# A change to a kernel

A Trainium2 kernel in raw Bass. Each change is traced through the code before it is run; then its result is given, and at the end why.

## The inputs

From the reference program:

~~~python
D_MODEL = 1024
BATCH = 1
SEQ = 2048
DEPTH = 1
CHUNK = 64
N_META = 16
PREFIX_LEN = 128
HEAD_DIM = 64
A_HEADS = 8
A_KV_HEADS = 2
A_GROUP = A_HEADS // A_KV_HEADS
WINDOW = 128
WINDOW_CHUNKS = WINDOW // CHUNK
B_HEADS = 8
Q_BLOCK = 128
D_MIX = (A_HEADS + B_HEADS) * HEAD_DIM
N_BUCKETS = 32
MAX_DISTANCE = 128
N_GROUPS = 4
EXPERTS_PER_GROUP = 8
N_EXPERTS = N_GROUPS * EXPERTS_PER_GROUP
TOP_K_IN_GROUP = 2
D_EXPERT = 512
MOE_BLOCK = 128
LN_EPS = 1e-5
DN_ALPHA = (2 * DEPTH) ** 0.25
DN_BETA = (8 * DEPTH) ** -0.25
N_IN = 2 * A_HEADS * 0 + A_HEADS * HEAD_DIM + 2 * A_KV_HEADS * HEAD_DIM + 3 * B_HEADS * HEAD_DIM + B_HEADS
kernel_name = "hybrid_swa_sink_fox_hmoe_block"
_drawn_inputs = setup_inputs
def setup_inputs(seed: int = 0) -> dict:
    key = jax.random.key(seed)
    ks = jax.random.split(key, 24)
    f32 = jnp.float32
    def nrm(k, shape, scale):
        return jax.random.normal(k, shape, f32) * scale
    return {
        'x': nrm(ks[0], (BATCH, SEQ, D_MODEL), 1.0),
        'meta': nrm(ks[1], (N_META, D_MODEL), 1.0),
        'ln_in_g': 1.0 + nrm(ks[2], (D_MODEL,), 0.02),
        'ln_in_b': nrm(ks[3], (D_MODEL,), 0.02),
        'rel_bias': nrm(ks[4], (N_BUCKETS, A_HEADS), 0.5),
        'w_in': nrm(ks[5], (DEPTH, D_MODEL, N_IN), D_MODEL ** -0.5),
        'b_f': jnp.linspace(1.0, 6.0, B_HEADS, dtype=f32)[None, :] + nrm(ks[6], (DEPTH, B_HEADS), 0.1),
        'sinks': nrm(ks[7], (DEPTH, A_HEADS), 0.5),
        'w_o': nrm(ks[8], (DEPTH, D_MIX, D_MODEL), D_MIX ** -0.5 * DN_BETA),
        'ln1_g': 1.0 + nrm(ks[9], (DEPTH, D_MODEL), 0.02),
        'ln1_b': nrm(ks[10], (DEPTH, D_MODEL), 0.02),
        'w_rg': nrm(ks[11], (DEPTH, D_MODEL, N_GROUPS), D_MODEL ** -0.5),
        'b_rg': nrm(ks[12], (DEPTH, N_GROUPS), 0.01),
        'w_re': nrm(ks[13], (DEPTH, D_MODEL, N_EXPERTS), D_MODEL ** -0.5),
        'b_re': nrm(ks[14], (DEPTH, N_EXPERTS), 0.01),
        'w_e_gate': nrm(ks[15], (DEPTH, N_EXPERTS, D_MODEL, D_EXPERT), D_MODEL ** -0.5),
        'w_e_up': nrm(ks[16], (DEPTH, N_EXPERTS, D_MODEL, D_EXPERT), D_MODEL ** -0.5),
        'w_e_down': nrm(ks[17], (DEPTH, N_EXPERTS, D_EXPERT, D_MODEL), D_EXPERT ** -0.5 * DN_BETA),
        'ln2_g': 1.0 + nrm(ks[18], (DEPTH, D_MODEL), 0.02),
        'ln2_b': nrm(ks[19], (DEPTH, D_MODEL), 0.02),
    }
def setup_inputs(seed=0):
    import zlib
    import numpy as np
    out = dict(_drawn_inputs(seed))
    spreads = {}
    factors = {'meta': 8.022,
     'sinks': 64.0,
     'b_rg': 7.108,
     'b_re': 19.711,
     'ln2_g': 8.469,
     'ln2_b': 8.271}
    for name, (base, spread) in spreads.items():
        noise = np.random.default_rng([zlib.crc32(name.encode()), seed]).standard_normal(out[name].shape)
        drawn = base * np.exp(spread * noise) if base else spread * noise
        out[name] = __import__('jax').numpy.asarray(drawn.astype(out[name].dtype))
    for name, factor in factors.items():
        out[name] = (out[name] * factor).astype(out[name].dtype)
    return out
~~~

## The kernel

This version passes the check below. Parts that the changes do not touch are left out, as marked.

~~~python
from contextlib import ExitStack
import concourse.bass as bass
from concourse import mybir
ALU = mybir.AluOpType
ACT = mybir.ActivationFunctionType
AX = mybir.AxisListType
F32 = mybir.dt.float32
F32R = mybir.dt.float32r
I32 = mybir.dt.int32
U32 = mybir.dt.uint32
P = 128
D = 1024
KT = D // P
SEQ = 2048
META = 16
TOK = SEQ + META
TILES = SEQ // P
HD = 64
A_HEADS = 8
A_KV = 2
# ... lines 21 to 32 left out
D_EXPERT = 512
# ... lines 34 to 43 left out
def wait(engine, sem, value):
    if isinstance(value, int) and value <= 0:
        return
    engine.wait_ge(sem, value)
class Space:
    def __init__(self, nc, ctx, phase, sems):
        self.nc, self.ctx, self.phase, self.sems = nc, ctx, phase, sems
        self.cleared = []
        ctx.callback(self.clear)
    def sb(self, name, shape, dt=F32):
        return self.ctx.enter_context(self.nc.sbuf_tensor(f"{self.phase}_{name}", shape, dt))
    def ps(self, name, shape, dt=F32):
        return self.ctx.enter_context(self.nc.psum_tensor(f"{self.phase}_{name}", shape, dt))
    def sem(self, name):
        self.cleared.append(self.nc.alloc_semaphore(name=f"{self.phase}_{name}"))
        return self.cleared[-1]
# ... lines 60 to 67 left out
def phase_project(nc, sems, ident, t, gates):
    with ExitStack() as ctx:
# ... lines 70 to 84 left out
        GW = GROUP_CHUNKS * P
        w_raw = m.sb("w_raw", [P, 2, KT, GW])
        w_hi = m.sb("w_hi", [P, 2, KT, GW], F32R)
        w_lo = m.sb("w_lo", [P, 2, KT, GW], F32R)
# ... lines 89 to 227 left out
        def _(act):
            def weights_high(sb, g):
# ... lines 230 to 235 left out
                nc.scalar.activation(w_hi[:, g % 2], w_raw[:, g % 2], ACT.Copy).then_inc(w_high, 1)
# ... lines 237 to 303 left out
        def _(dve):
            def weights_low(sb, g):
                G = GROUPS * sb + g
                dve.wait_ge(w_high, G + 1)
                nc.vector.tensor_tensor(w_lo[:, g % 2], w_raw[:, g % 2], w_hi[:, g % 2].bitcast(F32),
                                        ALU.subtract).then_inc(w_split, 1)
            def norm(tile, rows):
# ... lines 311 to 315 left out
                nc.vector.scalar_tensor_tensor(out=hrow[0:rows, slot], in0=xt[0:rows, slot],
                                               scalar=nmean[0:rows, slot:slot + 1], in1=gain[0:rows],
                                               op0=ALU.add, op1=ALU.mult).then_inc(normed, 1)
                dve.wait_ge(scaled, n + 1)
                dve.wait_ge(normed, n + 1)
                nc.vector.scalar_tensor_tensor(out=hrow[0:rows, slot], in0=hrow[0:rows, slot],
                                               scalar=rstd[0:rows, slot:slot + 1], in1=shift[0:rows],
                                               op0=ALU.mult, op1=ALU.add).then_inc(h_ready, 1)
            def turn_low(tile, out, high, src):
                dve.wait_ge(hT_high, tile[0] + 1)
                nc.vector.tensor_tensor(out, src, high.bitcast(F32), ALU.subtract).then_inc(hT_split, 1)
# ... lines 327 to 334 left out
            for j in range(4):
# ... lines 336 to 338 left out
                if j == 0:
                    weights_low(0, 0)
                    dve.wait_ge(wf_high, 1)
                    nc.vector.tensor_tensor(wf_lo[:, :, 0:B_HEADS], wf_raw[:], wf_hi[:, :, 0:B_HEADS].bitcast(F32),
                                            ALU.subtract).then_inc(wf_split, 1)
# ... lines 344 to 368 left out
        def _(pe):
# ... lines 370 to 387 left out
            def body(sb, first, last):
# ... lines 389 to 391 left out
                def turn_v(vi, c):
                    pe.wait_ge(chunk_out, CPS * sb + c + 1)
                    wait(pe, v_ready, 5 * sb + vi)
                    for j in range(4):
                        done = nc.tensor.transpose(ps_v[:, j * P:(j + 1) * P], vT[:, vi % 2, j * P:(j + 1) * P], ident[:])
                    done.then_inc(v_turned, 1)
                pe.wait_ge(hT_split, 1 + 4 * (sb + 1))
                for c in range(CPS):
# ... lines 400 to 408 left out
                    if first and (c in meta_chunks or c == CHUNKS):
                        i = meta_chunks.index(c) if c != CHUNKS else 10
                        done = products(ps_meta[:, i * META:(i + 1) * META], whi, wlo, mT_hi[:], mT_lo[:])
                        if c == CHUNKS:
                            done.then_inc(meta_done, 1)
# ... lines 414 to 419 left out
                if first:
# ... lines 421 to 425 left out
                    for i in range(4):
                        done = nc.tensor.transpose(ps_v[0:META, i * P:(i + 1) * P],
                                                   meta_out[:, meta_chunks.index(V_CHUNKS[i + 1])], ident[:])
                    done.then_inc(meta_turned, 1)
# ... lines 430 to 432 left out
    half = N_BUCKETS // 2
# ... lines 434 to 447 left out
def phase_window(nc, sems, ident, t, gates):
    with ExitStack() as ctx:
        m = Space(nc, ctx, "win", sems)
        PREV = META + CHUNK
        SPAN = PREV + P
# ... lines 453 to 466 left out
        tick = m.sb("tick", [1, 8])
# ... lines 468 to 649 left out
        def _(dve):
# ... lines 651 to 660 left out
            nc.vector.tensor_scalar(forget[:], forget[:], b_forget[:], None, ALU.add).then_inc(dstep, 1)
            dve.wait_ge(dstep, 1)
            nc.vector.tensor_scalar(fm[:], forget[:], 0.0, None, ALU.min).then_inc(dstep, 1)
            for kv in range(A_KV):
                dve.wait_ge(k_high, 2 * (kv + 1))
                for (src, dst), (_, high) in zip(windows(kv, k_lo), windows(kv, k_hi)):
                    nc.vector.tensor_tensor(dst, src, high.bitcast(F32), ALU.subtract).then_inc(k_split, 1)
            def queries_low(n, slot, use):
                dve.wait_ge(q_high, n + 1)
                nc.vector.tensor_tensor(q_two[HD:P, slot], q_raw[HD:P, slot], q_two[HD:P, slot].bitcast(F32),
                                        ALU.subtract).then_inc(q_split, 1)
            def add_bias(n, slot, use, half):
                add = bias0 if is_tile(n, 0) else bias
# ... lines 674 to 687 left out
                if half == 1:
                    wait(dve, sink_exp, n - 1)
                    nc.vector.tensor_tensor(gap[:, slot], sink[:], top[:, slot], ALU.subtract).then_inc(gapped, 1)
# ... lines 691 to 694 left out
            def sums(n, slot, use):
                dve.wait_ge(probs, A_HEADS * (n + 1))
                dve.wait_ge(sink_exp, n + 1)
                nc.vector.tensor_tensor(inv[:, slot], total[:, slot], esink[:, slot], ALU.add).then_inc(summed, 1)
# ... lines 699 to 713 left out
            nc.vector.tensor_tensor(forget[:], fa[:], fm[:], ALU.subtract).then_inc(dstep, 1)
            dve.wait_ge(dstep, 3)
            nc.vector.tensor_tensor_scan(fa[:], one[:].to_broadcast([B_HEADS, TOK]), forget[:], 0.0,
                                         ALU.mult, ALU.add).then_inc(dstep, 1)
# ... lines 718 to 739 left out
        def _(pe):
# ... lines 741 to 744 left out
            def scores(n, slot, use):
                pe.wait_ge(q_split, n + 1)
                for h in range(A_HEADS):
# ... lines 748 to 752 left out
                    done = nc.tensor.matmul(out, q_two[:, slot, h], window_of(k_lo, kv, n), start=False, stop=True)
                    if h % 2:
                        done.then_inc(s_done, 1)
            def turn(n, slot, use, i):
# ... lines 757 to 760 left out
                for j, h in enumerate(heads):
                    out = ps_pT[:, i % 2, j * P:(j + 1) * P]
                    if i % 2 == 0:
                        done = nc.tensor.transpose(out[0:PREV], s[:, slot, h, 0:PREV], ident[:])
                    else:
                        done = nc.tensor.transpose(out, s[:, slot, h, PREV:SPAN], ident[:])
                done.then_inc(p_turned, 1)
            def values(n, slot, use, kv):
# ... lines 769 to 773 left out
                cols = slice(kv * HD, (kv + 1) * HD)
# ... lines 775 to 777 left out
            def turn_back(n, slot, use):
                for kv in range(A_KV):
                    pe.wait_ge(oT_out, 2 * n + kv + 1)
                    for j in range(4):
                        done = nc.tensor.transpose(ps_o[kv][:, j * P:(j + 1) * P], oT[:, kv, j * P:(j + 1) * P], ident[:])
                    done.then_inc(o_turned, 1)
# ... lines 784 to 817 left out
def phase_forget(nc, sems, ident, t):
    with ExitStack() as ctx:
# ... lines 820 to 824 left out
        S_BANKS, T_BANKS = 3, 3
        P_SLOTS = 4
        SLOTS = 4
# ... lines 828 to 847 left out
        tick = m.sb("tick", [1, 8 * SLOTS])
# ... lines 849 to 912 left out
        def _(sp):
            def body(pair, last):
                for u in range(2):
                    head = 2 * pair + u
                    row = u * HD + pair * P
                    cols = bass.ds(A_KV * HD + row, HD)
# ... lines 919 to 929 left out
                    sp.dma_start(v_raw[:, 0:TILES], t["v"][0:SEQ, cols].rearrange("(b p) d -> p b d", p=P)
                                 ).then_inc(v_in, 16)
                    sp.dma_start(v_raw[0:META, TILES], t["v"][SEQ:TOK, cols]).then_inc(v_in, 16)
# ... lines 933 to 937 left out
        def _(pool):
# ... lines 939 to 943 left out
            def split_low(pair, u):
                head = 2 * pair + u
                pool.wait_ge(k_high, head + 1)
                nc.gpsimd.tensor_tensor(k_lo[:, u], k_raw[:], k_hi[:, u].bitcast(F32), ALU.subtract).then_inc(k_split, 1)
                pool.wait_ge(k_split, head + 1)
                pool.wait_ge(q_high, head + 1)
                nc.gpsimd.tensor_tensor(q_two[HD:P, u], q_raw[HD:P], q_two[HD:P, u].bitcast(F32),
                                        ALU.subtract).then_inc(q_split, 1)
                pool.wait_ge(q_split, head + 1)
                pool.wait_ge(v_high, head + 1)
                nc.gpsimd.tensor_tensor(v_lo[:, u], v_raw[:], v_hi[:, u].bitcast(F32), ALU.subtract).then_inc(v_split, 1)
# ... lines 955 to 969 left out
        def _(act):
# ... lines 971 to 980 left out
            def exponentials(pair, n, piece, first, width):
# ... lines 982 to 985 left out
                done = nc.scalar.activation(s[:, slot, first:first + width], s[:, slot, first:first + width], ACT.Exp,
                                            bias=ntop[:, slot:slot + 1], accum_out=total[:, n % (2 * SLOTS), piece:piece + 1])
                done.then_inc(probs, 1)
            def probabilities_high(pair, number, blocks):
                act.wait_ge(p_turned, GRS * pair + number + 1)
                wait(act, pv_group, GRS * pair + number + 1 - P_SLOTS)
                cols = slice(0, len(blocks) * P)
                nc.scalar.activation(pT_hi[:, number % P_SLOTS, cols], ps_pT[number % T_BANKS][:, cols],
# ... lines 994 to 1001 left out
            def body(pair, last):
                for x, _ in steps():
# ... lines 1004 to 1010 left out
                    for work, *which in interleaved(exps, high):
                        work(pair, *which)
                        if work is probabilities_high:
                            copy_output(pair, which[0] - COPY)
# ... lines 1015 to 1023 left out
        def _(dve):
            def add_bias(pair, n, number, key, width):
# ... lines 1026 to 1036 left out
                nc.vector.memset(tick[:, 8 * slot + c:8 * slot + c + 1], 0.0)
                nc.vector.tensor_tensor_reduce(out=s[:, slot, key:key + width], in0=ps_s[number % S_BANKS][:, 0:width],
                                               in1=ncum[:, u, key:key + width], scale=1.0, scalar=10 * MASK,
                                               op0=ALU.add, op1=ALU.max, accum_out=mx[:, slot, c:c + 1]
# ... lines 1041 to 1045 left out
            def probabilities_low(pair, number, blocks):
                dve.wait_ge(pT_high, GRS * pair + number + 1)
                slot, cols = number % P_SLOTS, slice(0, len(blocks) * P)
                nc.vector.tensor_tensor(pT_lo[:, slot, cols], ps_pT[number % T_BANKS][:, cols],
                                        pT_hi[:, slot, cols].bitcast(F32),
                                        ALU.subtract).then_inc(pT_split, 1)
            def outputs_of(pair, number):
# ... lines 1053 to 1058 left out
                nc.vector.tensor_reduce(inv[:, slot:slot + 1], total[:, n % (2 * SLOTS), 0:len(pieces(n))],
                                        AX.X, ALU.add).then_inc(summed, 1)
# ... lines 1061 to 1083 left out
        def _(pe):
            def scores(pair, n, number, key, width):
# ... lines 1086 to 1095 left out
                done = nc.tensor.matmul(bank[:, 0:width], q, k_lo[:, u, key:key + width], start=False,
                                        stop=masked >= key + width)
                if masked < key + width:
                    done = nc.tensor.matmul(bank[:, masked - key:width], ident_r[:],
                                            future_r[:, masked - P * i:key + width - P * i], start=False, stop=True)
                done.then_inc(s_done, 1)
            def turn(pair, n, number, blocks):
# ... lines 1103 to 1105 left out
                for j, (_, key, width) in enumerate(blocks):
                    done = nc.tensor.transpose(ps_pT[number % T_BANKS][0:width, j * P:(j + 1) * P],
                                               s[:, n % SLOTS, key:key + width], ident[:])
                done.then_inc(p_turned, 1)
            def values(pair, number):
# ... lines 1111 to 1119 left out
                for j, (b, _, width) in enumerate(blocks):
# ... lines 1121 to 1125 left out
                    done = nc.tensor.matmul(out, v_lo[0:width, u, b], high, start=False, stop=b == i + 1)
                done.then_inc(pv_group, 1)
# ... lines 1128 to 1148 left out
def phase_mix(nc, sems, ident, t, logits):
    with ExitStack() as ctx:
        m = Space(nc, ctx, "mix", sems)
        NR = N_GROUPS + N_EXPERTS
        gain = m.sb("gain", [P, D])
        shift = m.sb("shift", [P, D])
        w_raw = m.sb("w_raw", [P, 2, D])
        w_hi = m.sb("w_hi", [P, KT, D], F32R)
        w_lo = m.sb("w_lo", [P, KT, D], F32R)
# ... lines 1158 to 1215 left out
        def _(sp):
# ... lines 1217 to 1227 left out
            for k in range(KT):
                wait(sp, w_split, k - 1)
                sp.dma_start(w_raw[:, k % 2], t["w_o"][0, k * P:(k + 1) * P, :]).then_inc(w_in[k % 2], 16)
# ... lines 1231 to 1241 left out
        def _(act):
            for k in range(KT):
                act.wait_ge(w_in[k % 2], 16 * (k // 2 + 1))
                nc.scalar.activation(w_hi[:, k], w_raw[:, k % 2], ACT.Copy).then_inc(w_high, 1)
# ... lines 1246 to 1276 left out
        def _(dve):
            for k in range(KT):
                dve.wait_ge(w_high, k + 1)
                nc.vector.tensor_tensor(w_lo[:, k], w_raw[:, k % 2], w_hi[:, k].bitcast(F32), ALU.subtract).then_inc(w_split, 1)
            def turned_low(n, slot, use):
                dve.wait_ge(oT_high, n + 1)
                nc.vector.tensor_tensor(oT_lo[:, slot], ps_oT[:], oT_hi[:, slot].bitcast(F32), ALU.subtract).then_inc(oT_split, 1)
            def residual(n, slot, use):
                dve.wait_ge(h_in[slot], 16 * (use + 1))
                dve.wait_ge(mixed, n + 1)
                nc.vector.scalar_tensor_tensor(out=r[:, slot], in0=h[:, slot], scalar=ALPHA, in1=ps_mix[:],
                                               op0=ALU.mult, op1=ALU.add).then_inc(summed, 1)
            def norm(n, slot, use):
# ... lines 1290 to 1293 left out
                nc.vector.scalar_tensor_tensor(out=h1[:, slot], in0=r[:, slot], scalar=nmean[:, slot:slot + 1],
                                               in1=gain[:], op0=ALU.add, op1=ALU.mult).then_inc(normed, 1)
                dve.wait_ge(scaled, n + 1)
                dve.wait_ge(normed, n + 1)
                nc.vector.scalar_tensor_tensor(out=h1[:, slot], in0=h1[:, slot], scalar=rstd[:, slot:slot + 1],
                                               in1=shift[:], op0=ALU.mult, op1=ALU.add).then_inc(h1_ready, 1)
            def keep_logits(n, slot, use):
                dve.wait_ge(routed, n + 1)
                nc.vector.tensor_tensor(logits[:, bass.ds(n, 1), :].squeeze(1), ps_router[:, 0:NR], b_router[:],
                                        ALU.add).then_inc(logits_ready, 1)
# ... lines 1304 to 1316 left out
        def _(pe):
            def turn_o(n, slot, use):
                pe.wait_ge(o_in[slot], 16 * (use + 1))
                wait(pe, oT_split, n)
                for k in range(KT):
                    done = nc.tensor.transpose(ps_oT[:, k], o[:, slot, k * P:(k + 1) * P], ident[:])
                done.then_inc(o_turned, 1)
            def mix(n, slot, use):
                pe.wait_ge(oT_split, n + 1)
                wait(pe, summed, n)
                for c in range(D // 512):
                    out, cols = ps_mix[:, c * 512:(c + 1) * 512], slice(c * 512, (c + 1) * 512)
                    for k in range(KT):
                        nc.tensor.matmul(out, oT_hi[:, slot, k], w_hi[:, k, cols], start=k == 0, stop=False)
                        nc.tensor.matmul(out, oT_hi[:, slot, k], w_lo[:, k, cols], start=False, stop=False)
                        done = nc.tensor.matmul(out, oT_lo[:, slot, k], w_hi[:, k, cols], start=False, stop=k == KT - 1)
                done.then_inc(mixed, 1)
            def route(n, slot, use):
                pe.wait_ge(h1_ready, n + 1)
                wait(pe, h1T_ready, n)
                for k in range(KT):
                    done = nc.tensor.transpose(ps_hT[:, k], h1[:, slot, k * P:(k + 1) * P], ident[:])
                done.then_inc(h1_turned, 1)
                pe.wait_ge(h1T_ready, n + 1)
                wait(pe, logits_ready, n)
                for k in range(KT):
                    done = nc.tensor.matmul(ps_router[:, 0:NR], h1T[:, k], w_router[:, k], start=k == 0, stop=k == KT - 1)
                done.then_inc(routed, 1)
# ... lines 1345 to 1358 left out
def phase_route(nc, sems, ident, t, logits, route):
    with ExitStack() as ctx:
        m = Space(nc, ctx, "route", sems)
        T, G, E, X = TILES, N_GROUPS, PER_GROUP, N_EXPERTS
        left_g = m.sb("left_g", [P, G])
        left_x = m.sb("left_x", [P, X])
        before = m.sb("before", [P, P])
# ... lines 1366 to 1404 left out
        cleared = m.sem("cleared")
# ... lines 1406 to 1412 left out
        def _(sp):
            sp.wait_ge(consts, 10)
            sp.dma_start(t["row_token"].rearrange("(b p) a -> b (p a)", p=P), nobody[:]).then_inc(cleared, 16)
# ... lines 1416 to 1418 left out
        def _(pool):
# ... lines 1420 to 1440 left out
            pool.wait_ge(cleared, 16)
# ... lines 1442 to 1455 left out
        def _(dve):
# ... lines 1457 to 1473 left out
            v.tensor_tensor(gcand[:], gl, wide(gmax[:], G), ALU.subtract).then_inc(to_exp, 1)
            dve.wait_ge(exped, 1)
            then(v.tensor_reduce(gweight[:], gexp[:], AX.X, ALU.add))
            then(v.reciprocal(gweight[:], gweight[:]))
            then(v.tensor_scalar(hide[:], group[:], 1.0, -NEG, ALU.subtract, ALU.mult))
            for g in range(G):
                cols = slice(g * E, (g + 1) * E)
                v.tensor_tensor(el[:, :, cols], xl[:, :, cols], group[:, :, g:g + 1].to_broadcast([P, T, E]), ALU.mult)
            then(v.memset(first[:], 0.0))
            for g in range(G):
                cols = slice(g * E, (g + 1) * E)
                last = v.tensor_tensor(el[:, :, cols], el[:, :, cols], hide[:, :, g:g + 1].to_broadcast([P, T, E]), ALU.add)
            then(last)
            for i in range(2):
# ... lines 1488 to 1492 left out
                if i == 0:
                    then(v.scalar_tensor_tensor(out=el[:], in0=pick[0][:], scalar=10 * NEG, in1=el[:],
                                                op0=ALU.mult, op1=ALU.add))
            v.tensor_tensor(both[:], pick[0][:], pick[1][:], ALU.add).then_inc(both_ready, 1)
            v.tensor_tensor(den[:], top[1][:], top[0][:], ALU.subtract).then_inc(to_exp, 1)
            dve.wait_ge(exped, 2)
            then(v.tensor_scalar(den[:], ratio[:], 1.0, None, ALU.add))
# ... lines 1500 to 1503 left out
            for n in range(T):
                then(v.tensor_tensor(base[:, n + 1], base[:, n], ps_count[:, n], ALU.add))
            then(v.tensor_scalar(count_i[:], base[:, T], float(P - 1), None, ALU.add))
            then(v.tensor_scalar(count_i[:], count_i[:], P.bit_length() - 1, None, ALU.arith_shift_right))
            then(v.tensor_copy(blocks[:], count_i[:]))
            then(v.tensor_tensor_scan(ends[:], one_x[:], blocks[:], 0.0, ALU.mult, ALU.add))
            then(v.tensor_tensor(blocks[:], ends[:], blocks[:], ALU.subtract))
            then(v.tensor_scalar(blocks[:], blocks[:], float(P), None, ALU.mult))
            then(v.tensor_tensor(place[:], base[:, 0:T], ps_rank[:], ALU.add))
            then(v.tensor_tensor(place[:], place[:], row(blocks[:], X), ALU.add))
            for i in range(2):
                then(v.tensor_tensor(cand[:], place[:], pick[i][:], ALU.mult))
                then(v.tensor_reduce(row_f[:], cand[:], AX.X, ALU.add))
# ... lines 1517 to 1519 left out
            then(v.tensor_reduce(expert_f[:], passed[:], AX.X, ALU.add))
# ... lines 1521 to 1528 left out
            then(v.tensor_scalar(pairs_i[:], ends[0:1, X - 1:X], float(1 - 2 * LEAST_PAIRS), None, ALU.add))
# ... lines 1530 to 1534 left out
            then(v.tensor_tensor(route["tokens"][:, 0:ROWS], route["tokens"][:, 0:ROWS], codes, ALU.add))
# ... lines 1536 to 1538 left out
            pe.wait_ge(both_ready, 1)
            flat = both[:].rearrange("p t x -> p (t x)")
            nc.tensor.matmul(ps_rank[:].rearrange("p t x -> p (t x)"), before[:], flat, start=True, stop=True)
            nc.tensor.matmul(ps_count[:].rearrange("p t x -> p (t x)"), ones[:], flat, start=True,
                             stop=True).then_inc(counted, 1)
            pe.wait_ge(tok_in, 16)
            nc.tensor.transpose(ps_tok[:, 0:ROWS], rows_tok[:], ident[0:ROWS, 0:ROWS]).then_inc(tok_turned, 1)
def phase_experts(nc, sems, ident, t, route):
# ... lines 1547 to 1557 stand in the diff
        code = [m.sb(f"code{i}", [P, 1], I32) for i in range(2)]
        tick = m.sb("tick", [1, 1])
        x = m.sb("x", [P, 2, D])
        xT_hi = m.sb("xT_hi", [P, 2, KT, P], F32R)
        xT_lo = m.sb("xT_lo", [P, 2, KT, P], F32R)
        sig = m.sb("sig", [P, D_EXPERT])
        act_g = m.sb("act_g", [P, D_EXPERT])
        hid = m.sb("hid", [P, D_EXPERT])
        hT_hi = m.sb("hT_hi", [P, DT, P], F32R)
        hT_lo = m.sb("hT_lo", [P, DT, P], F32R)
        y = m.sb("y", [P, 2, D])
        ps_gu = m.ps("ps_gu", [P, 2, D_EXPERT])
        ps_y = m.ps("ps_y", [P, D])
        ps_x = m.ps("ps_x", [P, KT, P])
        ps_h = m.ps("ps_h", [P, DT, P])
# ... lines 1573 to 1583 stand in the diff
        x_in = [m.pool_dma_sem(f"x_in{i}") for i in range(2)]
        x_turned = m.sem("x_turned")
        xT_high = m.sem("xT_high")
        xT_split = m.sem("xT_split")
        gu_used = m.sem("gu_used")
        dn_used = m.sem("dn_used")
        sigmoid = m.sem("sigmoid")
        silu = m.sem("silu")
        hidden = m.sem("hidden")
        h_turned = m.sem("h_turned")
        hT_high = m.sem("hT_high")
        hT_split = m.sem("hT_split")
# ... lines 1596 to 1615 stand in the diff
            body(0, 0, 0)
            body(1, 1, 0)
            body(2, 0, 1)
            body(3, 1, 1)
            with engine.Fori(2, pairs) as pair:
                body(2 * pair, 0, pair)
                body(2 * pair + 1, 1, pair)
            return pairs
        def is_block(b, number):
            return isinstance(b, int) and b == number
        def before(b, slot, use):
            return b - 1, 1 - slot, use if slot else use - 1
        def after(b, slot, use):
            return b + 1, 1 - slot, use + 1 if slot else use
        @block.sync
        def _(sp):
            def look_up(b):
                return (sp.value_load(route["expert"][0:1, bass.ds(b, 1)], min_val=0, max_val=N_EXPERTS - 1),
                        sp.value_load(route["fresh"][0:1, bass.ds(b, 1)], min_val=0, max_val=1))
            def fetch_gate_up(b):
# ... lines 1636 to 1714 stand in the diff
            def gu_highs(b, ks):
# ... lines 1716 to 1723 stand in the diff
                    if k % (DT // 2) == 0:
                        act.wait_ge(dn_in[k // (DT // 2)], 16 * (b + 1))
                    wait(act, dn_used, DT * (b - 1) + k + 1)
                    nc.scalar.activation(d_hi[:, k], d_raw[:, k], ACT.Copy).then_inc(dn_high, 1)
            def x_high(b, slot):
                act.wait_ge(x_turned, b + 1)
                wait(act, gu_used, KT * (b - 1))
                nc.scalar.activation(xT_hi[:, slot], ps_x[:], ACT.Copy).then_inc(xT_high, 1)
            def swish(b):
                act.wait_ge(gu_used, KT * (b + 1))
                wait(act, silu, b)
                nc.scalar.activation(sig[:], ps_gu[:, 0], ACT.Sigmoid).then_inc(sigmoid, 1)
            def hidden_high(b):
                act.wait_ge(h_turned, b + 1)
                wait(act, dn_used, DT * b)
                nc.scalar.activation(hT_hi[:], ps_h[:], ACT.Copy).then_inc(hT_high, 1)
            def output(b, slot, use):
                act.wait_ge(dn_used, DT * (b + 1))
# ... lines 1742 to 1758 stand in the diff
            dn_highs(2 * pairs - 1)
            output(2 * pairs - 1, 1, pairs - 1)
        @block.vector
        def _(dve):
            def pick_index(b, slot, use):
                wait(dve, x_in[slot], 16 * use)
                nc.vector.tensor_scalar(index[slot][:], route["tokens"][:, bass.ds(b, 1)], 0.0, None,
                                        ALU.add).then_inc(indexed, 1)
            def pick_code(b, slot, use):
                wait(dve, y_stored[slot], 16 * use)
                nc.vector.tensor_scalar(code[slot][:], route["codes"][:, bass.ds(b, 1)], 0.0, None,
# ... lines 1770 to 1784 stand in the diff
            def swish(b):
                dve.wait_ge(sigmoid, b + 1)
                nc.vector.tensor_tensor(act_g[:], ps_gu[:, 0], sig[:], ALU.mult).then_inc(silu, 1)
                dve.wait_ge(silu, b + 1)
                wait(dve, h_turned, b)
                nc.vector.tensor_tensor(hid[:], act_g[:], ps_gu[:, 1], ALU.mult).then_inc(hidden, 1)
            def hidden_low(b):
                dve.wait_ge(hT_high, b + 1)
                nc.vector.tensor_tensor(hT_lo[:], ps_h[:], hT_hi[:].bitcast(F32), ALU.subtract).then_inc(hT_split, 1)
# ... lines 1794 to 1811 stand in the diff
            dn_lows(2 * pairs - 1)
        @block.tensor
        def _(pe):
            def gate_up(b, slot):
# ... lines 1816 to 1834 stand in the diff
                        nc.tensor.matmul(out, hT_hi[:, k], d_lo[:, k, cols], start=False, stop=False)
                        done = nc.tensor.matmul(out, hT_lo[:, k], d_hi[:, k, cols], start=False, stop=k == DT - 1)
                    done.then_inc(dn_used, 1)
            def turn_x(b, slot, use):
                pe.wait_ge(x_in[slot], 16 * (use + 1))
                wait(pe, xT_split, b)
                for k in range(KT):
                    done = nc.tensor.transpose(ps_x[:, k], x[:, slot, k * P:(k + 1) * P], ident[:])
                done.then_inc(x_turned, 1)
            def turn_hidden(b):
                pe.wait_ge(hidden, b + 1)
                wait(pe, hT_split, b)
                for k in range(DT):
                    done = nc.tensor.transpose(ps_h[:, k], hid[:, k * P:(k + 1) * P], ident[:])
                done.then_inc(h_turned, 1)
            turn_x(0, 0, 0)
            def body(b, slot, use):
                gate_up(b, slot)
                turn_x(*after(b, slot, use))
                if not is_block(b, 0):
                    down(b - 1)
                turn_hidden(b)
            pairs = block_pairs(pe, body)
            down(2 * pairs - 1)
def phase_combine(nc, sems, t, route):
    with ExitStack() as ctx:
# ... lines 1861 to 1944 left out
        def _(dve):
            dve.wait_ge(const_in, 32)
            def add_experts(n, slot, use):
# ... lines 1948 to 1950 left out
                nc.vector.scalar_tensor_tensor(out=base[:, slot], in0=y0[:, slot], scalar=gates[0],
                                               in1=base[:, slot], op0=ALU.mult, op1=ALU.add).then_inc(first_added, 1)
                dve.wait_ge(first_added, n + 1)
                nc.vector.scalar_tensor_tensor(out=base[:, slot], in0=y1[:, slot], scalar=gates[1],
                                               in1=base[:, slot], op0=ALU.mult, op1=ALU.add).then_inc(added, 1)
            add_experts(0, 0, 0)
            def body(n, slot, use):
# ... lines 1958 to 1962 left out
                nc.vector.scalar_tensor_tensor(out=out[:, slot], in0=base[:, slot], scalar=nmean[:, slot:slot + 1],
                                               in1=gain[:], op0=ALU.add, op1=ALU.mult).then_inc(normed, 1)
                dve.wait_ge(scaled, n + 1)
                dve.wait_ge(normed, n + 1)
                nc.vector.scalar_tensor_tensor(out=out[:, slot], in0=out[:, slot], scalar=rstd[:, slot:slot + 1],
                                               in1=shift[:], op0=ALU.mult, op1=ALU.add).then_inc(ready, 1)
            tiles(dve, body)
def hybrid_block_kernel(nc, t):
    with ExitStack() as ctx:
# ... lines 1972 to 1976 left out
        ident = ctx.enter_context(nc.sbuf_tensor("ident", [P, P], F32))
        with ExitStack() as early:
            gate_rows = Space(nc, early, "gates", ctx)
# ... lines 1980 to 2014 left out
~~~

## The check

Each version is built for the chip and then run in the instruction-level simulator with its race detector on. The run must end, and the outputs must be finite and agree with the reference within bounds. A version can fail by a data race, a semaphore race, a deadlock, NaN or inf, wrong values, a read of memory that it has not written, or a refusal by the build. The simulator fills memory that was never written with NaN and refuses most reads of bytes that still belong to an earlier tile. The race detector takes semaphore waits and drains, with what follows from them, as order. Queue order serves between TensorE's matmuls and transposes, except in the row-tile case below; on another engine it does not order a compute instruction's write after an earlier compute instruction's read, whatever the distance. It also counts as data races, when nothing orders them, two engines on one PSUM bank and 32-partition quadrant, reads included; two matmuls from different row tiles of one tiling mode into one bank and quadrant; and two Pool instructions in which different Q7 cores both read or both write the same 16 partitions, the cores being counted from each operand's start partition. A wait on an engine's compute instruction covers its earlier compute instructions. Most reads of SBUF or PSUM bytes last written under another tensor's name are refused, padding included.

## Change 1, to the kernel above

~~~diff
--- before.py
+++ after.py
@@ -1547,11 +1547,10 @@
     with ExitStack() as ctx:
         m = Space(nc, ctx, "moe", sems)
         DT = D_EXPERT // P
-        RING = 4
         w_raw = m.sb("w_raw", [P, KT, 2, D_EXPERT])
         d_raw = m.sb("d_raw", [P, DT, D])
-        w_hi = m.sb("w_hi", [P, RING, 2 * D_EXPERT], F32R)
-        w_lo = m.sb("w_lo", [P, RING, 2 * D_EXPERT], F32R)
+        w_hi = m.sb("w_hi", [P, KT, 2 * D_EXPERT], F32R)
+        w_lo = m.sb("w_lo", [P, KT, 2 * D_EXPERT], F32R)
         d_hi = m.sb("d_hi", [P, DT, D], F32R)
         d_lo = m.sb("d_lo", [P, DT, D], F32R)
         index = [m.sb(f"index{i}", [P, 1], I32) for i in range(2)]
@@ -1573,11 +1572,9 @@
         gu_in = [m.sem(f"gu_in{i}") for i in range(2)]
         dn_in = [m.sem(f"dn_in{i}") for i in range(2)]
         gu_high = m.sem("gu_high")
-        gu_split_dve = m.sem("gu_split_dve")
-        gu_split_pool = m.sem("gu_split_pool")
+        gu_split = m.sem("gu_split")
         dn_high = m.sem("dn_high")
-        dn_split_dve = m.sem("dn_split_dve")
-        dn_split_pool = m.sem("dn_split_pool")
+        dn_split = m.sem("dn_split")
         cleared = m.sem("cleared")
         indexed = m.sem("indexed")
         coded = m.sem("coded")
@@ -1596,20 +1593,7 @@
         y_copied = m.sem("y_copied")
         y_stored = [m.pool_dma_sem(f"y_stored{i}") for i in range(2)]
         block = ctx.enter_context(nc.Block())
-        GU_POOL = [2, 5]
-        DN_POOL = [1]
-        GU_DVE = [k for k in range(KT) if k not in GU_POOL]
-        DN_DVE = [k for k in range(DT) if k not in DN_POOL]
-        GU_STEP = len(GU_DVE) // len(GU_POOL)
-        DN_STEP = len(DN_DVE) // len(DN_POOL)
-        def gu_count(b, k):
-            if k in GU_POOL:
-                return gu_split_pool, len(GU_DVE) * b + GU_STEP * (GU_POOL.index(k) + 1)
-            return gu_split_dve, len(GU_DVE) * b + GU_DVE.index(k) + 1
-        def dn_count(b, k):
-            if k in DN_POOL:
-                return dn_split_pool, len(DN_DVE) * b + DN_STEP * (DN_POOL.index(k) + 1)
-            return dn_split_dve, len(DN_DVE) * b + DN_DVE.index(k) + 1
+        EARLY = 6
         def block_pairs(engine, body):
             more = engine.value_load(route["more_pairs"][0:1, 0:1], min_val=0, max_val=ROWS // 2 - LEAST_PAIRS)
             pairs = engine.snap(more + LEAST_PAIRS)
@@ -1636,79 +1620,60 @@
                 expert, fresh = look_up(b)
                 for half in range(2):
                     ks = slice(half * KT // 2, (half + 1) * KT // 2)
-                    wait(sp, *gu_count(b - 1, KT // 2 * (half + 1) - 1))
-                    wait(sp, *gu_count(b - 1, GU_POOL[half]))
+                    wait(sp, gu_split, KT * (b - 1) + KT // 2 * (half + 1))
                     for j, name in enumerate(("w_e_gate", "w_e_up")):
                         src = t[name][0, bass.ds(expert, 1)].squeeze(0).rearrange("(k p) n -> p k n", p=P)
                         sp.dma_start(w_raw[:, ks, j], src[:, ks], cond=fresh).then_inc(gu_in[half], 16)
             def fetch_down(b):
                 expert, fresh = look_up(b)
-                wait(sp, *dn_count(b - 1, DT - 1))
-                wait(sp, *dn_count(b - 1, DN_POOL[-1]))
+                wait(sp, dn_split, DT * b)
                 for half in range(2):
                     ks = slice(half * DT // 2, (half + 1) * DT // 2)
                     src = t["w_e_down"][0, bass.ds(expert, 1)].squeeze(0).rearrange("(k p) n -> p k n", p=P)
                     sp.dma_start(d_raw[:, ks], src[:, ks], cond=fresh).then_inc(dn_in[half], 16)
             fetch_gate_up(0)
+            fetch_down(0)
+            fetch_gate_up(1)
             def body(b, slot, use):
-                fetch_gate_up(b + 1)
-                fetch_down(b)
+                if not is_block(b, 0):
+                    fetch_down(b)
+                fetch_gate_up(b + 2)
             block_pairs(sp, body)
         @block.gpsimd
         def _(pool):
-            def gather_waits(b):
+            def touch():
+                nc.gpsimd.tensor_tensor(tick[:], tick[:], tick[:], ALU.add)
+            def gather(b, slot, use):
                 pool.wait_ge(indexed, b + 1)
                 wait(pool, x_turned, b - 1)
-            def gather(b, slot, use):
+                touch()
                 pool.indirect_dma_start(out=x[:, slot], out_offset=None, in_=t["h1"],
                                         in_offset=bass.IndirectOffsetOnAxis(ap=index[slot][:], axis=0),
                                         bounds_check=SEQ - 1, oob_is_err=False).then_inc(x_in[slot], 16)
-            def scatter_waits(b):
+            def scatter(b, slot):
                 pool.wait_ge(coded, b + 1)
                 pool.wait_ge(y_copied, b + 1)
-            def scatter(b, slot):
+                touch()
                 pool.indirect_dma_start(out=t["y"], in_=y[:, slot], in_offset=None,
                                         out_offset=bass.IndirectOffsetOnAxis(ap=code[slot][:], axis=0),
                                         bounds_check=2 * SEQ - 1, oob_is_err=False).then_inc(y_stored[slot], 16)
-            def gu_low(b, k):
-                pool.wait_ge(gu_high, KT * b + k + 1)
-                nc.gpsimd.tensor_tensor(w_lo[:, k % RING], w_raw[:, k].rearrange("p j n -> p (j n)"),
-                                        w_hi[:, k % RING].bitcast(F32), ALU.subtract).then_inc(gu_split_pool, GU_STEP)
-            def dn_low(b, k):
-                pool.wait_ge(dn_high, DT * b + k + 1)
-                nc.gpsimd.tensor_tensor(d_lo[:, k], d_raw[:, k], d_hi[:, k].bitcast(F32),
-                                        ALU.subtract).then_inc(dn_split_pool, DN_STEP)
             nc.gpsimd.memset(tick[:], 0.0).then_inc(cleared, 1)
             nc.gpsimd.memset(x[:], 0.0).then_inc(cleared, 1)
             pool.wait_ge(cleared, 2)
-            gather_waits(0)
             gather(0, 0, 0)
-            gather_waits(1)
             gather(1, 1, 0)
             def body(b, slot, use):
-                if not is_block(b, 0):
-                    gather_waits(b + 1)
-                gu_low(b, GU_POOL[0])
+                if not (is_block(b, 0) or is_block(b, 1)):
+                    scatter(b - 2, slot)
                 if not is_block(b, 0):
                     gather(*after(b, slot, use))
-                early = is_block(b, 0) or is_block(b, 1)
-                if not early:
-                    scatter_waits(b - 2)
-                gu_low(b, GU_POOL[1])
-                if not early:
-                    scatter(b - 2, slot)
-                if not is_block(b, 0):
-                    dn_low(b - 1, DN_POOL[0])
             pairs = block_pairs(pool, body)
-            scatter_waits(2 * pairs - 2)
-            dn_low(2 * pairs - 1, DN_POOL[0])
             scatter(2 * pairs - 2, 0)
-            scatter_waits(2 * pairs - 1)
-            nc.gpsimd.tensor_tensor(tick[:], tick[:], tick[:], ALU.add)
             scatter(2 * pairs - 1, 1)
             for i in range(2):
                 pool.wait_ge(x_in[i], 16 * (pairs + 1 - i))
-                pool.wait_ge(gu_in[i], 32 * (2 * pairs + 1))
+                pool.wait_ge(gu_in[i], 32 * (2 * pairs + 2))
+                pool.wait_ge(dn_in[i], 16 * (2 * pairs))
                 pool.wait_ge(y_stored[i], 16 * pairs)
         @block.scalar
         def _(act):
@@ -1716,8 +1681,8 @@
                 for k in ks:
                     if k % (KT // 2) == 0:
                         act.wait_ge(gu_in[k // (KT // 2)], 32 * (b + 1))
-                    wait(act, gu_used, KT * b + k + 1 - RING)
-                    nc.scalar.activation(w_hi[:, k % RING], w_raw[:, k].rearrange("p j n -> p (j n)"),
+                    wait(act, gu_used, KT * (b - 1) + k + 1)
+                    nc.scalar.activation(w_hi[:, k], w_raw[:, k].rearrange("p j n -> p (j n)"),
                                          ACT.Copy).then_inc(gu_high, 1)
             def dn_highs(b):
                 for k in range(DT):
@@ -1742,17 +1707,17 @@
                 wait(act, y_stored[slot], 16 * use)
                 nc.scalar.activation(y[:, slot], ps_y[:], ACT.Copy).then_inc(y_copied, 1)
             x_high(0, 0)
+            gu_highs(0, range(KT))
             def body(b, slot, use):
-                gu_highs(b, range(0, KT // 2))
                 if not is_block(b, 0):
                     if not is_block(b, 1):
                         output(b - 2, slot, use - 1)
                     hidden_high(b - 1)
-                gu_highs(b, range(KT // 2, KT))
-                if not is_block(b, 0):
                     dn_highs(b - 1)
+                gu_highs(b + 1, range(0, EARLY))
                 swish(b)
                 x_high(b + 1, 1 - slot)
+                gu_highs(b + 1, range(EARLY, KT))
             pairs = block_pairs(act, body)
             output(2 * pairs - 2, 0, pairs - 1)
             hidden_high(2 * pairs - 1)
@@ -1770,15 +1735,14 @@
                                         ALU.add).then_inc(coded, 1)
             def gu_lows(b, ks):
                 for k in ks:
-                    if k in GU_DVE:
-                        dve.wait_ge(gu_high, KT * b + k + 1)
-                        nc.vector.tensor_tensor(w_lo[:, k % RING], w_raw[:, k].rearrange("p j n -> p (j n)"),
-                                                w_hi[:, k % RING].bitcast(F32), ALU.subtract).then_inc(gu_split_dve, 1)
+                    dve.wait_ge(gu_high, KT * b + k + 1)
+                    nc.vector.tensor_tensor(w_lo[:, k], w_raw[:, k].rearrange("p j n -> p (j n)"),
+                                            w_hi[:, k].bitcast(F32), ALU.subtract).then_inc(gu_split, 1)
             def dn_lows(b):
-                for k in DN_DVE:
+                for k in range(DT):
                     dve.wait_ge(dn_high, DT * b + k + 1)
                     nc.vector.tensor_tensor(d_lo[:, k], d_raw[:, k], d_hi[:, k].bitcast(F32),
-                                            ALU.subtract).then_inc(dn_split_dve, 1)
+                                            ALU.subtract).then_inc(dn_split, 1)
             def x_low(b, slot):
                 dve.wait_ge(xT_high, b + 1)
                 nc.vector.tensor_tensor(xT_lo[:, slot], ps_x[:], xT_hi[:, slot].bitcast(F32), ALU.subtract).then_inc(xT_split, 1)
@@ -1794,18 +1758,17 @@
             def body(b, slot, use):
                 if not is_block(b, 0):
                     pick_index(*after(b, slot, use))
-                gu_lows(b, range(0, KT // 2))
-                if not is_block(b, 0):
                     hidden_low(b - 1)
-                gu_lows(b, range(KT // 2, KT))
-                if not is_block(b, 0):
                     dn_lows(b - 1)
                     pick_code(*before(b, slot, use))
+                gu_lows(b + 1, range(0, EARLY))
                 swish(b)
                 x_low(b + 1, 1 - slot)
+                gu_lows(b + 1, range(EARLY, KT))
             pick_index(0, 0, 0)
             pick_index(1, 1, 0)
             x_low(0, 0)
+            gu_lows(0, range(KT))
             pairs = block_pairs(dve, body)
             pick_code(2 * pairs - 1, 1, pairs - 1)
             hidden_low(2 * pairs - 1)
@@ -1816,19 +1779,19 @@
                 pe.wait_ge(xT_split, b + 1)
                 wait(pe, hidden, b)
                 for k in range(KT):
-                    wait(pe, *gu_count(b, k))
+                    pe.wait_ge(gu_split, KT * b + k + 1)
                     for j in range(2):
                         out, cols = ps_gu[:, j], slice(j * D_EXPERT, (j + 1) * D_EXPERT)
-                        nc.tensor.matmul(out, xT_hi[:, slot, k], w_hi[:, k % RING, cols], start=k == 0, stop=False)
-                        nc.tensor.matmul(out, xT_hi[:, slot, k], w_lo[:, k % RING, cols], start=False, stop=False)
-                        done = nc.tensor.matmul(out, xT_lo[:, slot, k], w_hi[:, k % RING, cols],
+                        nc.tensor.matmul(out, xT_hi[:, slot, k], w_hi[:, k, cols], start=k == 0, stop=False)
+                        nc.tensor.matmul(out, xT_hi[:, slot, k], w_lo[:, k, cols], start=False, stop=False)
+                        done = nc.tensor.matmul(out, xT_lo[:, slot, k], w_hi[:, k, cols],
                                                 start=False, stop=k == KT - 1)
                     done.then_inc(gu_used, 1)
             def down(b):
                 pe.wait_ge(hT_split, b + 1)
                 wait(pe, y_copied, b)
                 for k in range(DT):
-                    wait(pe, *dn_count(b, k))
+                    pe.wait_ge(dn_split, DT * b + k + 1)
                     for j in range(D // 512):
                         out, cols = ps_y[:, j * 512:(j + 1) * 512], slice(j * 512, (j + 1) * 512)
                         nc.tensor.matmul(out, hT_hi[:, k], d_hi[:, k, cols], start=k == 0, stop=False)
~~~

### Trace

1. The hunks in order.
- Allocation: `RING` goes; `w_hi`, `w_lo` grow from `[P, 4, 1024]` to `[P, 8, 1024]` F32R in SBUF.
- Semaphores: the `_dve`/`_pool` pairs merge into `gu_split`, `dn_split`.
- `gu_count`, `dn_count` go; `EARLY = 6` is added.
- Sync: waits use the merged counts; the prologue adds `fetch_down(0)`, `fetch_gate_up(1)`; the body fetches down(b) and gate/up(b+2).
- Pool: `gu_low`, `dn_low` go; `touch()` on `tick` precedes each gather and scatter; final waits change on `gu_in`, `dn_in`.
- Scalar: `w_hi[:, k]`, wait on `gu_used` one block back; `gu_highs` runs one block ahead.
- - Vector: all low parts move here, `gu_lows` one block ahead.
- Tensor: waits on `gu_split`, `dn_split`; index `k` replaces `k % RING`.

2. Does the phase fit in SBUF? KiB per partition, with KT = 8, DT = 4: `w_raw` 8·2·512·4 B = 32; `d_raw` 16; `w_hi` 32; `w_lo` 32; `d_hi` 16; `d_lo` 16; `x` 8; `xT_hi` 8; `xT_lo` 8; `sig`, `act_g`, `hid` 2 each = 6; `hT_hi`, `hT_lo` 2 each = 4; `y` 8. The sum is 186, against 154 before. `ident` adds 0.5, and `index`, `code`, `tick` a few bytes. The Trainium skill, SBUF — State Buffer, gives about 208 KiB usable after the descriptor scratch, so about 21 KiB remain. The sizes of `route` and `logits` are left out; `logits` rows are 16 tiles by `NR` = 36 floats, about 2.3 KiB. The printed tensors fit.

3. Sync waits on `w_raw`. `wait(sp, gu_split, KT * (b - 1) + KT // 2 * (half + 1))`: b=0 gives −4 and 0, both skipped; b=1 gives 4 and 8; b=5 gives 36 and 40. Value 4 is `gu_lows(0)` at k=3, which followed `gu_high` ≥ 4, so both readers of chunks 0..3 are finished before the DMA overwrites them. The second half matches at k=7.

4. How far do the fetches go? The last body has b = 2·pairs−1 and fetches gate/up of block 2·pairs+1, waiting `gu_split` ≥ 8·2·pairs+4 and +8. Vector runs `gu_lows(b + 1)` up to block 2·pairs, total 8·(2·pairs+1): exactly reached. Fetches cover blocks 0..2·pairs+1, 2·pairs+2 fetches at 32 per half, matching `32 * (2 * pairs + 2)`. Down fetches cover 0..2·pairs−1 at 16 each, matching `16 * (2 * pairs)`.

5. Is `look_up(2·pairs+1)` inside `route["expert"]` and `route["fresh"]`? The old code reached index 2·pairs; the new reaches one further, and `pairs` may be as large as `ROWS // 2`, so ROWS+1 by the declared bounds. The widths of these tables and their writers are left out. The printed lines show neither an overrun nor its exclusion; this stays open.

6. Can a wait on `gu_in` or `dn_in` be met by the wrong DMA? Scalar waits `gu_in[half]` ≥ 32·(b+1). The DMAs of block b+1 on that half issue only after `gu_split` passes block b's half, which follows that wait. `wait(sp, dn_split, DT * b)` likewise holds down(b) until `dn_lows(b-1)` ends, behind `dn_in` ≥ 16·b. One block is in flight per semaphore.

7. Overwrite of `w_hi`, `w_lo`. Scalar waits `gu_used` ≥ 8(b−1)+k+1 before writing `w_hi[:, k]` for block b: block 1, k=0 waits 1; block 1, k=7 waits 8; block 0 waits nothing. That is the last matmul reading chunk k of the previous block. The Vector read of the old `w_hi[:, k]` precedes it through `pe.wait_ge(gu_split, ...)`. The Vector write of `w_lo[:, k]` follows `gu_high`, which follows the same `gu_used`. Both tensors are fully written by the prologue calls before `gate_up(0)` reads each chunk.

8. Deadlock, first trips. Scalar: `x_high(0)`, `gu_highs(0, 0..7)`. Vector: `x_low(0)`, `gu_lows(0, 0..7)`; `gu_split` reaches 8. Sync releases fetch 1. Tensor `gate_up(0)` raises `gu_used` to 8. Scalar body 0: `gu_highs(1, 0..5)` needs `gu_in` ≥ 64 and `gu_used` ≤ 6, both available; `swish(0)` needs 8; `x_high(1)` needs `turn_x(1)`, which needs `x_in[1]` ≥ 16 from prologue `gather(1)`. Vector follows in the same order. `turn_hidden(0)` gets `hidden` = 1. Chunks 6, 7 bring `gu_split` to 16.

9. Trip 1 and the steady state. Sync in body 0 fetches block 2 at `gu_split` 12 and 16, then `fetch_down(1)` waits `dn_split` ≥ 4. Scalar body 1: `hidden_high(0)` needs `h_turned` 1, done; `dn_highs(0)` needs the prologue fetch; Vector `hidden_low(0)`, `dn_lows(0)` give `dn_split` 4. `gate_up(1)` needs `xT_split` 2, `hidden` 1, `gu_split` 9..16, all from body 0. In general Scalar body b needs `down(b-2)` from Tensor body b−1 for `output(b-2)`, and `down(b-1)` needs `y_copied` ≥ b−1 from that output. `gu_highs(b+1)` needs the fetch from Sync body b−1, which waits on `dn_lows(b-2)` and `gu_lows(b)`, both Vector body b−1. Every dependency points to the same or an earlier trip without a cycle.

10. Pool order. Body 2: `scatter(0)` waits `coded` 1 (Vector body 1) and `y_copied` 1 (start of Scalar body 2, after `down(0)`), then `gather(3)` feeds `turn_x(3)` in Tensor body 2. `down(0)` sits in Tensor body 1 behind `turn_x(2)`, fed by Pool body 1. Vector `pick_index(3)` waits `x_in[1]` ≥ 16, already met. The tail scatters wait `y_copied` 2·pairs−1 and 2·pairs, supplied by the two closing `output` calls.

11. Are the repeated `touch()` calls ordered? Each is `tensor_tensor(tick[:], tick[:], tick[:], ALU.add)`, reading and writing the `[1, 1]` tile, with no `then_inc`. The old code issued it once, after `pool.wait_ge(cleared, 2)` had ordered it behind the memset. Now the prologue runs `gather(0)` then `gather(1)`: touch, DMA, waits on `indexed` ≥ 2 (a Vector increment; `x_turned` ≥ 0 is skipped), touch again. The second touch writes `tick` after the first read it, and reads what the first wrote. No Pool compute instruction after the two memsets increments anything, so no wait can cover the first touch. Only core 0 is involved, but the check states that outside TensorE queue order does not order a write after an earlier read, whatever the distance. Could `x_in` carry the order? `pick_index(1, 1, 0)` waits `x_in[1]` ≥ 0, skipped, so `indexed` = 2 does not depend on the first gather's completion. The two accesses to `tick` are unordered.

12. Remaining places. The other removed waits (`gather_waits`, `scatter_waits`) reappear inside `gather` and `scatter`. `x[:, slot]` is overwritten after `x_turned` ≥ b−1; `y` after `y_stored`. PSUM users keep their waits: `swish` behind `gu_used`, `gate_up` behind `hidden`. The new Vector operands are SBUF with matching start partitions.

13. Weighing. Counts, space and progress close. The unordered write of `tick` by the second `touch()` occurs on every schedule, in the prologue of `phase_experts`. The lookup at 2·pairs+1 comes only at the loop's end and rests on omitted widths. The forecast is a data race on `tick`.

Verdict before the run: it fails with a data race (chance of passing: 27 in 100).

### Result

The version failed with a data race.

~~~text
RaceCondition: Single-core race (core 0)
READ(moe_tick) without proper synchronization with prior op WRITE(moe_tick) which is Pool instruction #225, but this READ is only synchronized with Pool instructions through #224.
Prior Instruction I-17131 :  PL TensorTensor wait:S[moe_indexed]>=1 out=[dt.float32@moe_tick_set:[[1, 1], [1, 1]]] in=[dt.float32@moe_tick_set:[[1, 1], [1, 1]], dt.float32@moe_tick_set:[[1, 1], [1, 1]]] op=AluOpType.add 
Current Instruction I-17136 :  PL TensorTensor wait:S[moe_indexed]>=2 out=[dt.float32@moe_tick_set:[[1, 1], [1, 1]]] in=[dt.float32@moe_tick_set:[[1, 1], [1, 1]], dt.float32@moe_tick_set:[[1, 1], [1, 1]]] op=AluOpType.add 
~~~

## Trying a fix

Step 11 found this fault. I-17131, with `moe_indexed` >= 1, is the touch of `gather(0, 0, 0)`, Pool instruction #225; I-17136, with `moe_indexed` >= 2, is that of `gather(1, 1, 0)`, ordered only through #224. Each touch needs a counted wait on its predecessor, in gathers and scatters alike.

~~~diff
--- before.py
+++ after.py
@@ -1556,5 +1556,5 @@
         index = [m.sb(f"index{i}", [P, 1], I32) for i in range(2)]
         code = [m.sb(f"code{i}", [P, 1], I32) for i in range(2)]
-        tick = m.sb("tick", [1, 1])
+        tick = m.sb("tick", [1, 2])
         x = m.sb("x", [P, 2, D])
         xT_hi = m.sb("xT_hi", [P, 2, KT, P], F32R)
@@ -1576,4 +1576,5 @@
         dn_high = m.sem("dn_high")
         dn_split = m.sem("dn_split")
+        touched = [m.sem(f"touched{i}") for i in range(2)]
         cleared = m.sem("cleared")
         indexed = m.sem("indexed")
@@ -1642,10 +1643,12 @@
         @block.gpsimd
         def _(pool):
-            def touch():
-                nc.gpsimd.tensor_tensor(tick[:], tick[:], tick[:], ALU.add)
+            def touch(i, done):
+                wait(pool, touched[i], done)
+                cell = tick[:, i:i + 1]
+                nc.gpsimd.tensor_tensor(cell, cell, cell, ALU.add).then_inc(touched[i], 1)
             def gather(b, slot, use):
                 pool.wait_ge(indexed, b + 1)
                 wait(pool, x_turned, b - 1)
-                touch()
+                touch(0, b)
                 pool.indirect_dma_start(out=x[:, slot], out_offset=None, in_=t["h1"],
                                         in_offset=bass.IndirectOffsetOnAxis(ap=index[slot][:], axis=0),
@@ -1654,5 +1657,5 @@
                 pool.wait_ge(coded, b + 1)
                 pool.wait_ge(y_copied, b + 1)
-                touch()
+                touch(1, b)
                 pool.indirect_dma_start(out=t["y"], in_=y[:, slot], in_offset=None,
                                         out_offset=bass.IndirectOffsetOnAxis(ap=code[slot][:], axis=0),
~~~

Gathers and scatters each run in block order, so touch b of a kind has exactly b predecessors; waiting for b on its own semaphore orders its read and write of its own cell. Block 0 follows the memset through `cleared`. Every awaited increment is earlier in the Pool stream, so no deadlock arises. Two semaphores replace the two merged away, and `tick` grows by 4 bytes. The omitted lookup tables and a fault hidden behind this early one remain the main risks. Chance of passing: 84 in 100.

The patched version passed the check.

The run confirms that the counted waits order the touches, and that no second fault lay behind them for these inputs; the patched version was not run on a chip. The patch cures the fault with real order. It gives up no part of the change: each touch waits for the one before it of its own kind. The separate columns and the two semaphores were tried only together, so neither is proven necessary. No printed place needs the same repair.

## Why change 1 failed

The rule comes from the message: a Pool read of what an earlier Pool instruction wrote needs a wait or a drain that covers that write; queue order does not serve. In the original kernel the same add ran once, and its only earlier writer, the memset, was covered by `cleared`. Among the printed lines only `touch` reads `tick`, and 0 + 0 leaves 0 in either order, so a chip's outputs would not change (not run).

The trace in hindsight. Step 11 decided it, and it holds: it named the two prologue touches, the missing increment on Pool and the skipped `x_turned` wait. It cited the write-after-read rule; the message reports the read-after-write side, which step 11 also named ("reads what the first wrote"). Step 2's total covers the printed tensors; whether everything fits also depended on left-out allocations such as `route`. The kernel built, which settles it. Step 5's doubt on `look_up` at 2·pairs+1 rested on left-out table widths; the patched version keeps `fetch_gate_up(b + 2)` and passed, so it is no fault for these inputs in the simulator; larger `pairs` were not run.

To carry over. When a change moves a dummy in-place instruction on a scratch tile from a single use into a helper called on every trip, check that each call after the first is ordered behind the previous call's instruction: by a wait on its increment or on that of a later compute instruction of the same engine, or by a drain. A wait on another engine's semaphore covers it only if that semaphore's increment itself follows from such order.
